# A change to a kernel

A Trainium2 kernel in Tile. Each change is traced through the code before it is run; then its result is given, and at the end why.

## The inputs

From the reference program:

~~~python
D_MODEL = 1024
BATCH = 1
SEQ = 512
DEPTH = 2
GRID_W = 64
CTX_LEN = 256
ROPE_THETA = 10000.0
NORM_EPS = 1e-6
SUBLN_EPS = 1e-5
LN_EPS = 1e-5
Q_BLOCK = 128
A_GROUPS = 8
A_WIDTH = D_MODEL // 2
A_GROUP_DIM = A_WIDTH // A_GROUPS
A_CHUNK = 128
B_HEADS = 4
B_HEAD_DIM = 64
B_V_DIM = 2 * B_HEAD_DIM
B_WIDTH = B_HEADS * B_V_DIM
B_QK = B_HEADS * 2 * B_HEAD_DIM
EVEN_IN = 3 * A_WIDTH + 2 * B_QK + 2 * B_WIDTH
EVEN_MIX = A_WIDTH + B_WIDTH
EVEN_SPLITS = (A_WIDTH, 2 * A_WIDTH, 3 * A_WIDTH, 3 * A_WIDTH + B_QK,
               3 * A_WIDTH + 2 * B_QK, 3 * A_WIDTH + 2 * B_QK + B_WIDTH)
C_HEADS = 8
C_NOPE = 128
C_ROPE = 64
C_V = 128
C_Q_RANK = 256
C_KV_RANK = 128
C_WIDTH = C_HEADS * C_V
ODD_IN = C_Q_RANK + C_KV_RANK + C_ROPE + C_WIDTH
ODD_SPLITS = (C_Q_RANK, C_Q_RANK + C_KV_RANK, C_Q_RANK + C_KV_RANK + C_ROPE)
N_EVEN = (DEPTH + 1) // 2
N_ODD = DEPTH // 2
kernel_name = 'hybrid_gmlp_diffattn_mla_prefix_dit'
F32 = jnp.float32
~~~

The reference program's inputs, by name, type and shape:

~~~text
x: float32 [1, 512, 1024]
c: float32 [1, 1024]
ctx: float32 [1, 256, 1024]
c_ctx: float32 [1024]
norm_w: float32 [2, 1024]
ada_w: float32 [2, 1024, 3072]
ada_b: float32 [2, 3072]
even_w_in: float32 [1, 1024, 3584]
a_ws: float32 [1, 8, 128, 128]
a_bs: float32 [1, 8, 128]
a_ln_w: float32 [1, 512]
a_ln_b: float32 [1, 512]
b_lq1: float32 [1, 64]
b_lk1: float32 [1, 64]
b_lq2: float32 [1, 64]
b_lk2: float32 [1, 64]
b_subln_w: float32 [1, 128]
even_w_out: float32 [1, 1024, 1024]
odd_w_in: float32 [1, 1024, 1472]
c_q_norm_w: float32 [1, 256]
c_wq_b: float32 [1, 256, 1536]
c_kv_norm_w: float32 [1, 128]
c_wkv_b: float32 [1, 128, 2048]
odd_w_out: float32 [1, 1024, 1024]
final_w: float32 [1024]
~~~

## The kernel

This version passes the check below.

~~~python
import math
from contextlib import ExitStack, contextmanager, nullcontext
import numpy as np
import concourse.bass as bass
import concourse.tile as tile
from concourse import mybir
from concourse.masks import make_identity
from concourse._compat import with_exitstack
F32 = mybir.dt.float32
F32R = mybir.dt.float32r
AF = mybir.ActivationFunctionType
ALU = mybir.AluOpType
AX = mybir.AxisListType
PSUM = bass.MemoryType.PSUM
P = 128
D = 1024
NL = 512
NC_ = 256
NT = 768
LAM_INIT = 0.8 - 0.6 * math.exp(-0.3 * 0)
ROT = [i ^ 16 for i in range(32)]
NO_SYNC = mybir.DependencyInfo(mybir.DependencyClass.NoSync, mybir.DependencyReason.DATA)
C_SCALE = 192.0 ** -0.5
@with_exitstack
def tile_backbone(ctx: ExitStack, tc: tile.TileContext, a: dict, out: bass.AP):
    nc = tc.nc
    PE, ACT, DVE, POOL, SP = nc.tensor, nc.scalar, nc.vector, nc.gpsimd, nc.sync
    cst = ctx.enter_context(tc.tile_pool(name="cst", bufs=1))
    wp = ctx.enter_context(tc.tile_pool(name="wp", bufs=3))
    sp = ctx.enter_context(tc.tile_pool(name="sp", bufs=2))
    ps_mm = ctx.enter_context(tc.tile_pool(name="ps_mm", bufs=2, space=PSUM))
    ps_s = ctx.enter_context(tc.tile_pool(name="ps_s", bufs=2, space=PSUM))
    ps_t = ctx.enter_context(tc.tile_pool(name="ps_t", bufs=2, space=PSUM))
    n_ = [0]
    def nm(s):
        n_[0] += 1
        return f"{s}_{n_[0]}"
    def pool(name, side):
        return tc.alloc_tile_pool(name=name, bufs=1, side=side, reuse_waits="tile")
    def til(pl, shape, dt, tag, bufs=1):
        return pl.tile(shape, dt, tag=tag, name=nm(tag), bufs=bufs)
    def mm_ps():
        return ps_mm.tile([P, 512], F32, tag="mm", name=nm("mm"))
    def tr_ps():
        return ps_t.tile([P, 512], F32, tag="tr", name=nm("tr"))
    def small(n=8):
        return sp.tile([P, n], F32, tag=f"s{n}", name=nm("s"), bufs=12 if n == 8 else 2)
    def split(src, h, l, scale=None, eng=None):
        if scale is None:
            ACT.activation(h, src, AF.Copy)
            (eng or DVE).tensor_tensor(l, src, h.bitcast(F32), op=ALU.subtract)
        else:
            ACT.activation(h, src, AF.Copy, scale=scale)
            DVE.scalar_tensor_tensor(l, src, scale, h.bitcast(F32), op0=ALU.mult, op1=ALU.subtract)
    def silu2(dst, src):
        ACT.activation(dst, src, AF.Tanh, scale=0.5)
        DVE.scalar_tensor_tensor(dst, dst, 1.0, src, op0=ALU.add, op1=ALU.mult)
    def mm3(ps, lhs, rhs, first, last):
        (lh, ll), (rh, rl) = lhs, rhs
        PE.matmul(ps, lh, rh, start=first, stop=False)
        PE.matmul(ps, lh, rl, start=False, stop=False)
        PE.matmul(ps, ll, rh, start=False, stop=last)
    @contextmanager
    def in_order(*engines):
        traced = nc.cur_bb.bb.instructions
        n = len(traced)
        yield
        last = {}
        for i in traced[n:]:
            if i.engine in [e.engine for e in engines]:
                if i.engine in last:
                    tc.add_manual_dep(i, last[i.engine], NO_SYNC, reason="in_order")
                last[i.engine] = i.name
    def const(name, shape):
        t = cst.tile(shape, F32, name=name + "_sb")
        SP.dma_start(t, a[name])
        return t
    def fill(pl, tag, n):
        pl.tile([P, n], F32, tag=tag, name=tag)
    fill(cst, "fill0", 96)
    ident = cst.tile([P, P], F32, name="ident")
    cvec = const("cvec", [P, 8, 2])
    fill(cst, "fill1", 64)
    fill(sp, "fill3", 64)
    p_xt = pool("xt", "left")
    p_mix = pool("mix", "left")
    p_bg = pool("bg", "left")
    p_fill = pool("fill", "right")
    fill(p_fill, "fill2", 136)
    p_in = pool("in", "right")
    xq = [til(p_in, [P, 6, 256], F32, "x", 4) for _ in range(4)]
    def load_x(j, t0, n):
        SP.dma_start(xq[j][:, t0:t0 + n, :], a["x"][j][:, t0:t0 + n, :])
    def load_raw(src):
        raw = wp.tile([P, 1024], F32, tag="raw", name=nm("wr"), bufs=2)
        SP.dma_start(raw, src)
        return raw
    def load_ada(n, pl, bufs):
        res = []
        for c in range(4):
            w = til(pl, [P, 2, 512], F32, "ada", bufs)
            SP.dma_start(w, a["ada"][n, c].rearrange("p (k n) -> p k n", k=2))
            res.append(w)
        return res
    for j in range(4):
        load_x(j, 0, 4)
    adab = const("adab", [P, 2, 6, 4])
    normw = const("normw", [P, 2, 8])
    wch = a["ew"]
    w0 = load_raw(wch[0])
    adaw = [load_ada(0, p_in, 12)]
    for j in range(4):
        load_x(j, 4, 2)
    adaw.append(load_ada(1, p_in, 12))
    make_identity(nc, ident)
    ones = cst.tile([P, 1], F32, name="ones")
    DVE.memset(ones, 1.0)
    mhalf = cst.tile([P, 32], F32, name="mhalf")
    DVE.memset(mhalf, -0.5)
    def rsqrt(dst, src, n):
        return POOL.tensor_tensor(dst, src, mhalf[:, :n], op=ALU.pow)
    c32 = til(p_bg, [P, 8, 32], F32, "c32")
    POOL.memset(c32, 0.0)
    ACT.activation(c32[:, :, :2], cvec, AF.Silu)
    AD = cst.tile([P, 2, 6, 4, 2], F32, name="AD")
    gT = cst.tile([P, 2, 8, 2], F32, name="gT")
    adab1 = cst.tile([P, 2, 4, 2], F32, name="adab1")
    def shift_of(li, kt, v):
        return AD[:, li, kt // 2, kt % 2, v:v + 1]
    def ada_chunk(li, j, ws):
        ps = tr_ps()
        for kt in range(8):
            for b in range(4):
                PE.matmul(ps[32 * b:32 * b + 32, :P], c32[:, kt, :], ws[kt // 2][:, kt % 2, b * P:(b + 1) * P],
                          start=kt == 0, stop=kt == 7)
        row = til(p_bg, [P, P], F32, "arow", 2)
        DVE.tensor_copy(row, ps[:, :P])
        ps = tr_ps()
        PE.transpose(ps[:, :P], row, ident)
        r = ps[:, :P].rearrange("p (b v) -> p b v", b=4)[:, :, :2]
        def wide(x):
            n = x.shape[1]
            return x.unsqueeze(2).to_broadcast([P, n, 2])
        if j < 4:
            DVE.tensor_tensor(AD[:, li, j, :2, :], r[:, :2], wide(adab[:, li, j, :2]), op=ALU.add)
            g = gT[:, li, 2 * j:2 * j + 2, :]
            DVE.tensor_tensor(g, r[:, 2:], wide(adab1[:, li, j, :]), op=ALU.add)
            DVE.tensor_tensor(g, g, wide(normw[:, li, 2 * j:2 * j + 2]), op=ALU.mult)
        else:
            DVE.tensor_tensor(AD[:, li, j, :, :], r, wide(adab[:, li, j, :]), op=ALU.add)
    ada_rest = [(0, 4), (0, 5)] + [(1, j) for j in range(6)]
    ada_loaded = []
    def ada_ahead():
        if len(ada_loaded) < 8:
            li, j = ada_rest[len(ada_loaded)]
            ada_loaded.append((li, j, load_ada(6 * li + j, p_a, 7)))
    ada_done = [0]
    def ada_step():
        if ada_done[0] < 8:
            ada_chunk(*ada_loaded[ada_done[0]])
            ada_done[0] += 1
            ada_ahead()
    def gate_rows(g, li, v):
        for j in range(2):
            ps = tr_ps()
            for b in range(4):
                PE.transpose(ps[:, b * P:(b + 1) * P], AD[:, li, 4 + j, b, v:v + 1].to_broadcast([P, P]), ident)
            DVE.tensor_scalar(g[:, j * 512:(j + 1) * 512], ps, 0.5, None, op0=ALU.mult)
    def ssq_quarter(xt, acc, j, t0, n):
        for t in range(t0, t0 + n):
            jk = sp.tile([P, 256], F32, tag="junk", name=nm("junk"))
            ACT.activation(jk, xt[:, t, :], AF.Square, accum_out=acc[:, t * 4 + j:t * 4 + j + 1])
    def rstd_of(acc, t0, n, marks=None):
        s = small(8)
        DVE.tensor_reduce(s[:, :n], acc[:, t0 * 4:(t0 + n) * 4].rearrange("p (t j) -> p t j", j=4), axis=AX.X, op=ALU.add)
        r = small(8)
        m = DVE.tensor_scalar(s[:, :n], s[:, :n], 1.0 / D, 1e-6, op0=ALU.mult, op1=ALU.add)
        p = rsqrt(r[:, :n], s[:, :n], n)
        if marks is not None:
            marks += [m.ins, p.ins]
        return r
    def rows_of(pl, r, n):
        rb = til(pl, [P, n * P], F32, f"rb{n}")
        ps = tr_ps()
        for t in range(n):
            PE.transpose(ps[:, t * P:(t + 1) * P], r[:, t:t + 1].to_broadcast([P, P]), ident)
        DVE.tensor_copy(rb, ps[:, :n * P])
        return rb
    def modulate(pl, li, xt, j, rb, xh, xl, v):
        t0, n = ((0, 4), (4, 2))[v]
        cols = slice(t0 * P, (t0 + n) * P)
        for i in range(2):
            kt = 2 * j + i
            ps = tr_ps()
            for t in range(n):
                PE.transpose(ps[:, t * P:(t + 1) * P], xt[:, t0 + t, i * P:(i + 1) * P], ident)
            m = til(pl, [P, NL], F32, "xm", 2)[:, :n * P]
            DVE.scalar_tensor_tensor(m, ps[:, :n * P], gT[:, li, kt, v:v + 1], rb, op0=ALU.mult, op1=ALU.mult)
            ACT.activation(xh[:, i, cols], m, AF.Identity, bias=shift_of(li, kt, v), scale=1.0)
            DVE.scalar_tensor_tensor(xl[:, i, cols], m, shift_of(li, kt, v), xh[:, i, cols].bitcast(F32),
                                     op0=ALU.add, op1=ALU.subtract)
    def load_w(src, pl=None, nb=0, eng=POOL, tags=("wo", "wo"), after=None):
        raw = load_raw(src)
        with tc.issue_after(after) if after else nullcontext():
            return split_w(raw, pl, nb, eng, tags)
    def split_w(raw, pl=None, nb=0, eng=POOL, tags=("wo", "wo")):
        if pl is None:
            h, l = (wp.tile([P, 1024], F32R, tag="w" + s, name=nm("w" + s)) for s in "hl")
        else:
            h, l = (til(pl, [P, 1024], F32R, t, nb) for t in tags)
        split(raw, h, l, eng=eng)
        return h, l
    def load_w256(srcs, pl=None, nb=0, eng=POOL, after=None):
        return [[x.rearrange("p (k n) -> p k n", k=4) for x in load_w(s, pl, nb, eng, after=after)] for s in srcs]
    def proj_tok(XT, w, pairs, evac):
        for p in pairs:
            ps = mm_ps().rearrange("p (i n) -> p i n", i=2)
            for i in range(2):
                t = 2 * p + i
                for kt in range(8):
                    XH, XL = XT[kt // 2]
                    s = (slice(None), kt % 2, slice(t * P, (t + 1) * P))
                    wh, wl = w[kt // 4]
                    mm3(ps[:, i, :], (XH[s], XL[s]), (wh[:, kt % 4, :], wl[:, kt % 4, :]), kt == 0, kt == 7)
            evac(p, ps)
    def proj_feat(XT, w, spans):
        h, l = (x.rearrange("p (k n) -> p k n", k=8) for x in w)
        res = []
        for t0, n in spans:
            ps = mm_ps()
            for kt in range(8):
                XH, XL = XT[kt // 2]
                s = (slice(None), kt % 2, slice(t0, t0 + n))
                mm3(ps[:, :n], (h[:, kt, :], l[:, kt, :]), (XH[s], XL[s]), kt == 0, kt == 7)
            res.append(ps[:, :n])
        return res
    SPANS = ((0, NL), (NL, NC_))
    def rope(pl, raw, dst):
        sh = til(pl, [P, NL], F32, "sh")
        DVE.stream_shuffle(sh, raw, ROT)
        POOL.tensor_tensor(dst, raw, cos, op=ALU.mult)
        POOL.tensor_tensor(sh, sh, sin, op=ALU.mult)
        DVE.tensor_tensor(dst, dst, sh, op=ALU.add)
    def half(r0):
        return slice(r0, r0 + 64)
    def stack_q(pl, q, n):
        qs = til(pl, [P, 2, n], F32R, "qs", 2)
        for m in range(2):
            a_, b_ = half(64 * m), half(64 - 64 * m)
            ACT.activation(qs[a_, m, :], q[a_, :n], AF.Copy)
            DVE.tensor_tensor(qs[b_, m, :], q[a_, :n], qs[a_, m, :].bitcast(F32), op=ALU.subtract)
        return qs
    def softmax_exp(S, e, sm, col, K):
        nmx = small(8)
        v = S if K == NT else S[:, :1, :]
        w = 384 if K == NT else 256
        DVE.tensor_reduce(nmx[:, :1], v[:, :, :w], axis=AX.XY, op=ALU.max, negate=True)
        ACT.activation(e.rearrange("p (c k) -> p c k", k=w), v[:, :, :w], AF.Exp, bias=nmx[:, :1],
                       scale=1.0, accum_out=sm[:, col:col + 1])
    def s_chunks(K):
        return ((0, 0, 384), (1, 384, 384)) if K == NT else ((0, NL, 256),)
    acc = small(24)
    def ssq_vector(j, t):
        jk = til(p_in, [P, 256], F32, "jk", 2)
        DVE.scalar_tensor_tensor(jk, xq[j][:, t, :], 1.0, xq[j][:, t, :], op0=ALU.mult, op1=ALU.mult,
                                 accum_out=acc[:, t * 4 + j:t * 4 + j + 1])
    for j in range(4):
        ssq_quarter(xq[j], acc, j, 0, 2)
        for t in range(2, 4):
            ssq_vector(j, t)
    marks = []
    rs = [rstd_of(acc, 0, 4, marks)]
    POOL.tensor_scalar(adab1, adab[:, :, :4, 2:], 1.0, None, op0=ALU.add)
    with tc.issue_after(marks[1]):
        ws_in = [split_w(w0)]
    def normalise(j, v):
        t0, n = ((0, 4), (4, 2))[v]
        for t in range(n):
            x_ = xq[j][:, t0 + t, :]
            ACT.activation(x_, x_, AF.Copy, scale=rs[v][:, t:t + 1])
    def modulate_in(j, v, i, xh, xl):
        t0, n = ((0, 4), (4, 2))[v]
        cols = slice(t0 * P, (t0 + n) * P)
        kt = 2 * j + i
        ps = tr_ps()[:, :n * P]
        for t in range(n):
            PE.transpose(ps[:, t * P:(t + 1) * P], xq[j][:, t0 + t, i * P:(i + 1) * P], ident)
        m = til(p_in, [P, NL], F32, "xm", 2)[:, :n * P]
        g = gT[:, 0, kt, v:v + 1]
        h = ACT.activation(xh[:, i, cols], ps, AF.Identity, bias=shift_of(0, kt, v), scale=g)
        if v == 0:
            DVE.tensor_scalar(m, ps, g, shift_of(0, kt, v), op0=ALU.mult, op1=ALU.add)
        else:
            ACT.activation(m, ps, AF.Identity, bias=shift_of(0, kt, v), scale=g)
        DVE.tensor_tensor(xl[:, i, cols], m, xh[:, i, cols].bitcast(F32), op=ALU.subtract)
        return h
    avb = [mm_ps() for _ in range(2)]
    for _ in range(2):
        S = ps_s.tile([P, 2, 512], F32, tag="S", name=nm("S"))
        avb += [S[:, c, :] for c in range(2)]
    XT = [tuple(til(p_xt, [P, 2, NT], F32R, f"x{s}{j}") for s in "hl") for j in range(4)]
    def adapt(j):
        ada_chunk(0, j, adaw[j])
        for v in range(2):
            for i in range(2):
                modulate_in(j, v, i, *XT[j])
    def av_part(j, w, ts):
        xh, xl = XT[j]
        wh, wl = w
        for t in ts:
            for i in range(2):
                s = (slice(None), i, slice(t * P, (t + 1) * P))
                mm3(avb[t], (xh[s], xl[s]), (wh[:, i, :], wl[:, i, :]), j == 0 and i == 0, j == 3 and i == 1)
    normalise(0, 0)
    ada_chunk(0, 0, adaw[0])
    for i in range(2):
        modulate_in(0, 0, i, *XT[0])
    for q in range(4):
        ssq_quarter(xq[q], acc, q, 4, 1)
        ssq_vector(q, 5)
    rs.append(rstd_of(acc, 4, 2))
    normalise(0, 1)
    for i in range(2):
        modulate_in(0, 1, i, *XT[0])
    for j in range(4):
        if j < 3:
            for v in range(2):
                normalise(j + 1, v)
        w = [x.rearrange("p (k n) -> p k n", k=2) for x in ws_in[j]]
        av_part(j, w, range(4))
        if j < 3:
            ws_in.append(load_w(wch[j + 1]))
            if j < 2:
                adaw.append(load_ada(j + 2, p_in, 12))
            adapt(j + 1)
        av_part(j, w, range(4, 6))
    p_in.release()
    p_a = pool("pa", "right")
    cos = const("cos", [P, NL])
    sin = const("sin", [P, NL])
    absT = const("absT", [P, 8])
    subw = const("subw", [P, 1])
    lnwb = til(p_a, [P, 2, 512], F32, "lnwb")
    SP.dma_start(lnwb, a["lnwb"])
    DVE.tensor_scalar(subw, subw, 1.0 - LAM_INIT, None, op0=ALU.mult)
    gav = [til(p_a, [P, 512], F32, "gav", 6) for _ in range(6)]
    for t in range(6):
        ACT.activation(gav[t], avb[t], AF.Gelu)
    vnh, vnl = (til(p_a, [P, 6, 512], F32R, "vn" + s) for s in "hl")
    mv = til(p_a, [P, 64, 2], F32, "mv")[:, :6, :]
    for t in range(6):
        st = small(8)
        DVE.bn_stats(st[:, :6], gav[t])
        DVE.bn_aggr(mv[:, t, :], st[:, :6])
    lrs = small(8)
    lva = small(8)
    DVE.tensor_scalar(lva[:, :6], mv[:, :, 1], 1e-5, None, op0=ALU.add)
    rsqrt(lrs[:, :6], lva[:, :6], 6)
    for t in range(6):
        v = gav[t]
        DVE.tensor_scalar(v, v, mv[:, t, 0:1], lrs[:, t:t + 1], op0=ALU.subtract, op1=ALU.mult)
        DVE.tensor_tensor(v, v, lnwb[:, 0, :], op=ALU.mult)
        DVE.tensor_tensor(v, v, lnwb[:, 1, :], op=ALU.add)
        split(v, vnh[:, t, :], vnl[:, t, :])
    ada_ahead()
    ada_ahead()
    au = [til(p_mix, [P, 6, 256], F32, "au", 2) for _ in range(2)]
    for b in range(2):
        def ev(p, ps, b=b):
            ACT.activation(au[b][:, 2 * p:2 * p + 2, :], ps, AF.Gelu)
            ada_step()
        proj_tok(XT, load_w256(wch[4 + 2 * b:6 + 2 * b], *((p_a, 8) if b else ())), range(3), ev)
    wsh, wsl = (x.rearrange("p (g n) -> p g n", g=8) for x in load_w(a["wsT"], p_a, 8))
    for g in range(8):
        ps = mm_ps()
        o = ps[:, :384].rearrange("p (t n) -> p t n", t=6)
        s = (slice(None), slice(None), slice(g * 64, (g + 1) * 64))
        mm3(o, (wsh[:, g, :], wsl[:, g, :]), (vnh[s], vnl[s]), True, True)
        u = au[g // 4][:, :, (g % 4) * 64:(g % 4 + 1) * 64]
        DVE.scalar_tensor_tensor(u, o, absT[:, g:g + 1], u,
                                 op0=ALU.add, op1=ALU.mult)
    for b in range(2):
        def ev(p, ps, b=b):
            z = sp.tile([P, 2, 256], F32, tag="z", name=nm("z"))
            ACT.activation(z, ps, AF.Silu)
            ada_step()
            POOL.tensor_tensor(au[b][:, 2 * p:2 * p + 2, :], au[b][:, 2 * p:2 * p + 2, :], z, op=ALU.mult)
        proj_tok(XT, load_w256(wch[8 + 2 * b:10 + 2 * b], p_a, 8), range(3), ev)
    p_a.release()
    p_b = pool("pb", "right")
    nlam = cst.tile([P, 1], F32, name="nlam")
    lqk = sp.tile([P, 4, 64], F32, tag="junk", name="lqk")
    SP.dma_start(lqk, a["lqk"])
    lpr = sp.tile([P, 2, 64], F32, tag="junk", name="lpr")
    DVE.tensor_tensor(lpr, lqk[:, 0::2, :], lqk[:, 1::2, :], op=ALU.mult)
    lsum = small(8)
    DVE.tensor_reduce(lsum[:, :2], lpr, axis=AX.X, op=ALU.add)
    ob = []
    late = []
    KL = til(p_b, [P, 2, NT], F32R, "kl")
    fill(p_b, "fill4", 16)
    for m in range(2):
        POOL.memset(KL[half(64 - 64 * m), m, :].bitcast(F32), 0.0)
    def diff_head(h, V):
        qr = til(p_b, [P, NT], F32, "qr", 2)
        raw = til(sp, [P, NL], F32, "z", 2)
        pl, pc = proj_feat(XT, load_w(wch[16 + 2 * h]), SPANS)
        evac = ACT.activation(raw, pl, AF.Copy, scale=0.125)
        if h == 0:
            with tc.issue_after(evac.ins):
                ACT.activation(lsum[:, 2:4], lsum[:, :2], AF.Exp)
            DVE.tensor_tensor(nlam, lsum[:, 3:4], lsum[:, 2:3], op=ALU.subtract)
            DVE.tensor_scalar(nlam, nlam, -LAM_INIT, None, op0=ALU.add)
        ACT.activation(qr[:, NL:], pc, AF.Copy, scale=0.125)
        rope(p_b, raw, qr[:, :NL])
        QS = stack_q(p_b, qr, NT)
        if h == 0:
            fill(p_b, "fill5", 112)
        kr = til(p_b, [P, NT], F32, "qr", 2)
        raw = til(sp, [P, NL], F32, "z", 2)
        pl, pc = proj_feat(XT, load_w(wch[17 + 2 * h]), SPANS)
        ACT.activation(raw, pl, AF.Copy)
        ACT.activation(kr[:, NL:], pc, AF.Copy)
        rope(p_b, raw, kr[:, :NL])
        KS = til(p_b, [P, 2, NT], F32R, "ks", 2)
        for m in range(2):
            a_, b_ = half(64 * m), half(64 - 64 * m)
            ACT.activation(KS[a_, m, :], kr[a_, :], AF.Copy)
            ACT.activation(KS[b_, m, :], kr[a_, :], AF.Copy)
            DVE.tensor_tensor(KL[a_, m, :], kr[a_, :], KS[a_, m, :].bitcast(F32), op=ALU.subtract)
        if late:
            late.pop()()
        sums = small(8)
        for pair in range(3):
            K = NT if pair < 2 else NC_
            kts = list(range(6)) if pair < 2 else [4, 5]
            es = []
            for i in range(2):
                qt = 2 * pair + i
                e0, e1 = (til(p_b, [P, K], F32, "e", 6) for _ in range(2))
                sm = small(8)
                qs = slice(qt * P, (qt + 1) * P)
                for m in range(2):
                    S = ps_s.tile([P, 2, 512], F32, tag="S", name=nm("S"))
                    for c, k0, n in s_chunks(K):
                        PE.matmul(S[:, c, :n], QS[:, m, qs], KS[:, m, k0:k0 + n], start=True, stop=False)
                    for c, k0, n in s_chunks(K):
                        PE.matmul(S[:, c, :n], QS[:, m, qs], KL[:, m, k0:k0 + n], start=False, stop=True)
                    softmax_exp(S, (e0, e1)[m], *((sm, 0) if m else (sums, qt)), K)
                w1 = small(8)
                DVE.reciprocal(w1[:, 0:1], sm[:, 0:1])
                DVE.scalar_tensor_tensor(w1[:, 1:2], sums[:, qt:qt + 1], nlam, w1[:, 0:1], op0=ALU.mult, op1=ALU.mult)
                DVE.scalar_tensor_tensor(e0, e1, w1[:, 1:2], e0, op0=ALU.mult, op1=ALU.add)
                es.append(e0)
            ah, al = [], []
            for j in range(len(kts) // 2):
                ps = tr_ps()
                for i in range(2):
                    for q in range(2):
                        PE.transpose(ps[:, i * 256 + q * P:i * 256 + (q + 1) * P],
                                     es[q][:, (2 * j + i) * P:(2 * j + i + 1) * P], ident)
                pv = ps.rearrange("p (i n) -> p i n", i=2)
                ah.append(til(p_b, [P, 2, 256], F32R, "ah", 3))
                al.append(til(p_b, [P, 2, 256], F32R, "al", 3))
                split(pv, ah[j], al[j])
            ps = tr_ps()
            for j, kt in enumerate(kts):
                s = (slice(None), kt, slice((h % 2) * P, (h % 2 + 1) * P))
                mm3(ps[:, :256], (V[0][s], V[1][s]), (ah[j // 2][:, j % 2, :], al[j // 2][:, j % 2, :]), j == 0, j == len(kts) - 1)
            ACT.activation(ob[h // 2][:, h % 2, pair * 256:(pair + 1) * 256], ps[:, :256], AF.Copy)
        o = ob[h // 2][:, h % 2, :]
        sq = til(p_b, [P, NT], F32, "e", 6)
        ACT.activation(sq, o, AF.Square)
        ps = tr_ps()
        for t in range(6):
            PE.matmul(ps[:, t:t + 1], sq[:, t * P:(t + 1) * P], ones, start=True, stop=True)
        r = small(8)
        rq = small(8)
        DVE.scalar_tensor_tensor(rq[:, :6], sums[:, :6], 1e-5, sums[:, :6], op0=ALU.mult, op1=ALU.mult)
        DVE.scalar_tensor_tensor(r[:, :6], ps[:, :6], 1.0 / 128, rq[:, :6], op0=ALU.mult, op1=ALU.add)
        rsqrt(r[:, :6], r[:, :6], 6)
        def scale_rows():
            for t0, n in ((0, 4), (4, 2)):
                ps = tr_ps()
                for t in range(n):
                    PE.transpose(ps[:, t * P:(t + 1) * P], r[:, t0 + t:t0 + t + 1].to_broadcast([P, P]), ident)
                s = slice(t0 * P, (t0 + n) * P)
                DVE.scalar_tensor_tensor(o[:, s], o[:, s], subw, ps[:, :n * P], op0=ALU.mult, op1=ALU.mult)
        late.append(scale_rows)
    for hp in range(2):
        V = tuple(til(p_b, [P, 6, 256], F32R, "v", 4) for _ in range(2))
        def ev(p, ps, V=V):
            split(ps, V[0][:, 2 * p:2 * p + 2, :], V[1][:, 2 * p:2 * p + 2, :])
        proj_tok(XT, load_w256(wch[12 + 2 * hp:14 + 2 * hp]), range(3), ev)
        ob.append(til(p_mix, [P, 2, NT], F32, "ob", 2))
        for h in (2 * hp, 2 * hp + 1):
            diff_head(h, V)
    p_b.release()
    p_res = pool("res", "right")
    p_mt = pool("mt", "right")
    MT = [None] * 4
    xres = []
    for b in range(2):
        MT[b] = tuple(til(p_mt, [P, 2, NT], F32R, "mt", 8) for _ in range(2))
        for i in range(2):
            for t0, n in ((0, 4), (4, 2)):
                ps = tr_ps()
                for t in range(n):
                    PE.transpose(ps[:, t * P:(t + 1) * P], au[b][:, t0 + t, i * P:(i + 1) * P], ident)
                s = slice(t0 * P, (t0 + n) * P)
                split(ps[:, :n * P], MT[b][0][:, i, s], MT[b][1][:, i, s], scale=2.0)
    late.pop()()
    gate0 = [til(p_mt, [P, D], F32, "gate", 2) for _ in range(2)]
    for v in range(2):
        gate_rows(gate0[v], 0, v)
    for hp in range(2):
        MT[2 + hp] = tuple(til(p_mt, [P, 2, NT], F32R, "mt", 8) for _ in range(2))
        for i in range(2):
            h = 2 * hp + i
            o = ob[hp][:, i, :]
            for (t0, n), ps in zip(SPANS, proj_feat(XT, load_w(wch[24 + h]), SPANS)):
                z = sp.tile([P, 512], F32, tag="z", name=nm("z"))
                silu2(z[:, :n], ps)
                s = slice(t0, t0 + n)
                DVE.tensor_tensor(o[:, s], o[:, s], z[:, :n], op=ALU.mult)
                split(o[:, s], MT[2 + hp][0][:, i, s], MT[2 + hp][1][:, i, s])
    fill(p_mt, "fill6", 16)
    for j in range(4):
        t = til(p_res, [P, 6, 256], F32, "xr", 4)
        SP.dma_start(t, a["x"][j])
        xres.append(t)
    acc = small(24)
    p_bg.release()
    p_mix.release()
    p_xt.release()
    p_wo = pool("wo", "right")
    def even_out(j, w, pairs):
        def ev(p, ps):
            y = sp.tile([P, 2, 256], F32, tag="z", name=nm("y"))
            g = gate0[p // 2][:, j * 256:(j + 1) * 256].unsqueeze(1).to_broadcast([P, 2, 256])
            DVE.tensor_tensor(y, ps, g, op=ALU.mult)
            x_ = xres[j][:, 2 * p:2 * p + 2, :]
            DVE.tensor_tensor(x_, x_, y, op=ALU.add)
            ssq_quarter(xres[j], acc, j, 2 * p, 2)
        proj_tok(MT, w, pairs, ev)
    for j in range(2):
        even_out(j, load_w256(a["ewo"][2 * j:2 * j + 2], eng=DVE), range(3))
    wo = [load_w256(a["ewo"][2 * j:2 * j + 2], p_wo, 8, DVE) for j in (2, 3)]
    fill(p_wo, "fill7", 48)
    for j in (2, 3):
        even_out(j, wo[j - 2], range(2))
    p_xt = pool("xt1", "left")
    p_n = pool("n1", "left")
    XT = [tuple(til(p_xt, [P, 2, NT], F32R, f"x{s}{j}") for s in "hl") for j in range(4)]
    wod = []
    for c in range(4):
        raw = wp.tile([P, 2, 448], F32, tag="raw", name=nm("wr"), bufs=2)
        SP.dma_start(raw, a["owa"][c].rearrange("p (k n) -> p k n", n=448))
        h, l = (wp.tile([P, 2, 448], F32R, tag="w" + s, name=nm("w" + s)) for s in "hl")
        split(raw, h, l, eng=POOL)
        wod.append((h, l))
    def low_rank(v, kts):
        t0, n, c0 = ((0, 4, 0), (4, 2, 192))[v]
        for kt in kts:
            XH, XL = XT[kt // 2]
            wh, wl = wod[kt // 2]
            for t in range(n):
                s = (slice(None), kt % 2, slice((t0 + t) * P, (t0 + t + 1) * P))
                mm3(banks[t0 + t][:, c0:448], (XH[s], XL[s]), (wh[:, kt % 2, c0:], wl[:, kt % 2, c0:]), kt == 0, kt == 7)
    r = rstd_of(acc, 0, 4)
    even_out(2, wo[0], range(2, 3))
    rb = rows_of(p_n, r, 4)
    for j in range(4):
        if j == 2:
            even_out(3, wo[1], range(2, 3))
        modulate(p_n, 1, xres[j], j, rb, *XT[j], 0)
    S = [ps_s.tile([P, 2, 512], F32, tag="S", name=nm("S")) for _ in range(2)]
    banks = [s_[:, c, :] for s_ in S for c in range(2)]
    r = rstd_of(acc, 4, 2)
    low_rank(0, range(0, 4))
    rb = rows_of(p_n, r, 2)
    for j in range(4):
        modulate(p_n, 1, xres[j], j, rb, *XT[j], 1)
    banks += [mm_ps(), mm_ps()]
    low_rank(0, range(4, 6))
    low_rank(1, range(0, 6))
    for v in (1, 0):
        low_rank(v, range(6, 8))
    p_n.release()
    p_wo.release()
    p_mt.release()
    p_ol = pool("ol", "right")
    p_r = pool("r1", "left")
    cqw = const("cqw", [P, 2])
    ckw = const("ckw", [P, 1])
    cr = til(p_r, [P, 6, 448], F32, "cr")
    krt = til(p_r, [P, NT], F32, "krt")
    Vp = tuple(til(p_ol, [P, 6, P], F32R, f"vp{s}") for s in "hl")
    Kp = tuple(til(p_ol, [P, NT], F32R, f"kp{s}") for s in "hl")
    KR = tuple(til(p_ol, [P, NT], F32R, f"kr{s}") for s in "hl")
    fill(p_ol, "fill8", 16)
    CQ = [tuple(til(p_ol, [P, NL], F32R, f"cq{s}{i}") for s in "hl") for i in range(2)]
    def rows_done(v):
        t0, n, c0 = ((0, 4, 0), (4, 2, 192))[v]
        cq, ckv, kr = cr[:, :, :256], cr[:, :, 256:384], cr[:, :, 384:448]
        st = small(8)
        for t in range(n):
            jk = sp.tile([P, 256], F32, tag="junk", name=nm("junk"))
            ACT.activation(jk[:, :P], ckv[:, t0 + t, :], AF.Square, accum_out=st[:, t:t + 1])
            if c0 == 0:
                jk = sp.tile([P, 256], F32, tag="junk", name=nm("junk"))
                if t < 2:
                    ACT.activation(jk, cq[:, t, :], AF.Square, accum_out=st[:, n + t:n + t + 1])
                else:
                    DVE.scalar_tensor_tensor(jk, cq[:, t, :], 1.0, cq[:, t, :], op0=ALU.mult, op1=ALU.mult,
                                             accum_out=st[:, n + t:n + t + 1])
        m = 2 * n if c0 == 0 else n
        DVE.tensor_scalar(st[:, :n], st[:, :n], 1.0 / 128, 1e-6, op0=ALU.mult, op1=ALU.add)
        if c0 == 0:
            DVE.tensor_scalar(st[:, n:m], st[:, n:m], 1.0 / 256, 1e-6, op0=ALU.mult, op1=ALU.add)
        rsqrt(st[:, :m], st[:, :m], m)
        yield
        if c0 == 0:
            for t in range(n):
                DVE.tensor_scalar(cq[:, t, :], cq[:, t, :], st[:, n + t:n + t + 1], C_SCALE, op0=ALU.mult, op1=ALU.mult)
            for i in range(2):
                ps = tr_ps()
                for t in range(4):
                    PE.transpose(ps[:, t * P:(t + 1) * P], cq[:, t, i * P:(i + 1) * P], ident)
                split(ps, CQ[i][0], CQ[i][1], scale=cqw[:, i:i + 1])
        for t in range(n):
            DVE.tensor_scalar(ckv[:, t0 + t, :], ckv[:, t0 + t, :], st[:, t:t + 1], None, op0=ALU.mult)
        yield
        split(ckv[:, t0:t0 + n, :], Vp[0][:, t0:t0 + n, :], Vp[1][:, t0:t0 + n, :])
        s = slice(t0 * P, (t0 + n) * P)
        ps = tr_ps()
        for t in range(n):
            PE.transpose(ps[:, t * P:(t + 1) * P], ckv[:, t0 + t, :], ident)
        split(ps[:, :n * P], Kp[0][:, s], Kp[1][:, s], scale=ckw)
        ps = tr_ps()
        for t in range(n):
            PE.transpose(ps[:64, t * P:(t + 1) * P], kr[:, t0 + t, :], ident)
        ACT.activation(krt[:64, s], ps[:64, :n * P], AF.Copy)
        DVE.tensor_copy(krt[64:, s], ps[:64, :n * P])
        if c0 == 0:
            krr = til(p_r, [P, NL], F32, "krr")
            rope(p_r, krt[:, s], krr)
            split(krr, KR[0][:, s], KR[1][:, s])
        else:
            split(krt[:, s], KR[0][:, s], KR[1][:, s])
    zT = []
    def gate_steps(hs):
        for h in hs:
            if h % 2 == 0:
                zT.append(til(p_ol, [P, 2, NL], F32, "zT", 4))
            tags = (("qs", "qs"), ("qn", "qn"))
            w = load_w(a["owz"][h], p_ol, 2, eng=DVE, tags=tags[h]) if h < 2 else load_w(a["owz"][h], eng=DVE)
            wh, wl = (x.rearrange("p (k n) -> p k n", k=8) for x in w)
            ps = mm_ps()
            for kt in range(8):
                XH, XL = XT[kt // 2]
                s = (slice(None), kt % 2, slice(0, NL))
                mm3(ps, (wh[:, kt, :], wl[:, kt, :]), (XH[s], XL[s]), kt == 0, kt == 7)
                if kt == 7:
                    silu2(zT[h // 2][:, h % 2, :], ps)
                yield
    def head_gates(hs):
        for _ in gate_steps(hs):
            pass
    def steps(g, n):
        for _ in range(n):
            next(g, None)
    def load_qk():
        wqT = [til(p_ol, [P, 4, 256], F32, "zT", 4) for _ in range(2)]
        for i in range(2):
            SP.dma_start(wqT[i], a["wqT"][i].rearrange("p (h n) -> p h n", h=4))
        wkT = til(p_ol, [P, 8, P], F32, "zT", 4)
        SP.dma_start(wkT, a["wkT"].rearrange("p (h n) -> p h n", h=8))
        return wqT, wkT
    for t in (4, 5, 0, 1, 2, 3):
        cut = 256 if t > 3 else 0
        DVE.tensor_copy(cr[:, t, cut:], banks[t][:, cut:448])
    rows = [rows_done(v) for v in range(2)]
    gates = gate_steps(range(2))
    with in_order(PE):
        next(rows[0])
        next(rows[1])
        steps(gates, 11)
        next(rows[0])
        qk = load_qk()
        steps(gates, 2)
        next(rows[0], None)
        steps(gates, 2)
        next(rows[1])
        next(rows[1], None)
        steps(gates, 16)
    wqT, wkT = qk
    fill(p_ol, "fill9", 112)
    WQ = []
    for i in range(2):
        WQ.append(tuple(til(p_ol, [P, 8, P], F32R, f"wqk{s}{i}") for s in "hl"))
        S = ps_s.tile([P, 2, 512], F32, tag="S", name=nm("S"))
        for hq in range(2):
            ps = S[:, hq, :]
            for k in range(4):
                h = 4 * hq + k
                PE.matmul(ps[:, k * P:(k + 1) * P], wqT[h // 4][:, h % 4, i * P:(i + 1) * P], wkT[:, h, :],
                          start=True, stop=True)
            pv = ps.rearrange("p (k n) -> p k n", k=4)
            split(pv, WQ[i][0][:, 4 * hq:4 * hq + 4, :], WQ[i][1][:, 4 * hq:4 * hq + 4, :])
    p_r.release()
    head_gates(range(2, 6))
    wv = tuple(x.rearrange("p (h n) -> p h n", h=8) for x in load_w(a["wv"], eng=DVE))
    wqr = tuple(x.rearrange("p (k n) -> p k n", k=2) for x in load_w(a["wqr"], eng=DVE))
    def rope_queries(hp):
        ps = mm_ps()
        for i in range(2):
            s = (slice(None), i, slice(hp * P, (hp + 1) * P))
            mm3(ps, (wqr[0][s], wqr[1][s]), CQ[i], i == 0, i == 1)
        raw = til(sp, [P, NL], F32, "z", 2)
        ACT.activation(raw, ps, AF.Copy)
        qrt = til(p_ol, [P, NL], F32, "qr")
        rope(p_ol, raw, qrt)
        return stack_q(p_ol, qrt, NL)
    def latent_queries(h):
        ps = mm_ps()
        for i in range(2):
            mm3(ps, (WQ[i][0][:, h, :], WQ[i][1][:, h, :]), CQ[i], i == 0, i == 1)
        QN = til(p_ol, [P, 2, NL], F32R, "qn", 2)
        split(ps, QN[:, 0, :], QN[:, 1, :])
        return QN
    QRs = [rope_queries(0)]
    QNs = [latent_queries(0)]
    head_gates((6, 7))
    p_xt.release()
    p_mc = pool("mc", "left")
    p_c2 = pool("pc2", "left")
    MC = [tuple(til(p_mc, [P, 2, NL], F32R, "mc", 8) for _ in range(2)) for _ in range(4)]
    def score_step(h, pair, q):
        m = h % 2
        QR, QN = QRs[h // 2], QNs[h]
        qs = slice((2 * pair + q) * P, (2 * pair + q + 1) * P)
        S = ps_s.tile([P, 2, 512], F32, tag="S", name=nm("S"))
        for c, k0, n in s_chunks(NT):
            ks = slice(k0, k0 + n)
            o = S[:, c, :n]
            PE.matmul(o, QR[:, m, qs], KR[0][:, ks], start=True, stop=False)
            mm3(o, (QN[:, 0, qs], QN[:, 1, qs]), (Kp[0][:, ks], Kp[1][:, ks]), False, False)
        for c, k0, n in s_chunks(NT):
            ks = slice(k0, k0 + n)
            PE.matmul(S[:, c, :n], QR[:, m, qs], KR[1][:, ks], start=False, stop=True)
        e = til(p_c2, [P, NT], F32, "e", 4)
        if h + pair + q == 0:
            fill(p_c2, "fill10", 96)
        sm = small(8)
        softmax_exp(S, e, sm, 0, NT)
        r = small(8)
        DVE.reciprocal(r[:, :1], sm[:, :1])
        late_c.append(ACT.activation(e, e, AF.Copy, scale=r[:, :1]).ins)
        return e
    def value_steps(h, pair, es, osp):
        ah, al = [], []
        for j in range(3):
            ps = tr_ps()
            for i in range(2):
                for q in range(2):
                    PE.transpose(ps[:, i * 256 + q * P:i * 256 + (q + 1) * P],
                                 es[q][:, (2 * j + i) * P:(2 * j + i + 1) * P], ident)
            pv = ps.rearrange("p (i n) -> p i n", i=2)
            ah.append(til(p_c2, [P, 2, 256], F32R, "ah", 5))
            al.append(til(p_c2, [P, 2, 256], F32R, "al", 5))
            split(pv, ah[j], al[j])
            yield
        ps = mm_ps()
        for kt in range(6):
            mm3(ps[:, :256], (Vp[0][:, kt, :], Vp[1][:, kt, :]), (ah[kt // 2][:, kt % 2, :], al[kt // 2][:, kt % 2, :]), kt == 0, kt == 5)
        s = slice(pair * 256, (pair + 1) * 256)
        split(ps[:, :256], osp[:, 0, s], osp[:, 1, s], scale=ckw)
        yield
    def head_out(h, osp):
        ps = mm_ps()
        mm3(ps, (wv[0][:, h, :], wv[1][:, h, :]), (osp[:, 0, :], osp[:, 1, :]), True, True)
        y = sp.tile([P, 512], F32, tag="z", name=nm("y"))
        DVE.tensor_tensor(y, ps, zT[h // 2][:, h % 2, :], op=ALU.mult)
        split(y, MC[h // 2][0][:, h % 2, :NL], MC[h // 2][1][:, h % 2, :NL])
    late_c = []
    steps_, osps, es = {}, {}, {}
    for n in range(18):
        h, pair = divmod(n, 2)
        if n < 16:
            if pair == 0:
                osps[h] = til(p_c2, [P, 2, NL], F32R, "op", 2)
            es[n] = [score_step(h, pair, 0)]
        if 1 <= n < 17:
            steps_[n - 1] = value_steps((n - 1) // 2, (n - 1) % 2, es[n - 1], osps[(n - 1) // 2])
            steps(steps_[n - 1], 2)
        if n < 16:
            es[n].append(score_step(h, pair, 1))
        if n > 1:
            steps(steps_[n - 2], 1)
        if 1 <= n < 17:
            steps(steps_[n - 1], 1)
        if n < 16:
            if pair == 0 and h < 7:
                QNs.append(latent_queries(h + 1))
            if pair == 1 and h % 2 == 0 and h < 6:
                QRs.append(rope_queries(h // 2 + 1))
            if n == 12:
                owo0 = load_w256(a["owo"][0:2], after=late_c[-1])
        if n > 2 and n % 2 == 1:
            head_out((n - 3) // 2, osps[(n - 3) // 2])
    p_c2.release()
    p_ol.release()
    p_wo = pool("wo1", "right")
    gate1, finw = (til(p_wo, [P, D], F32, "gate", 2) for _ in range(2))
    gate_rows(gate1, 1, 0)
    SP.dma_start(finw, a["finw"])
    acc = small(24)
    yt = [til(p_wo, [P, D], F32, "yt", 4) for _ in range(4)]
    def odd_out(j, w, ts):
        c = slice(j * 256, (j + 1) * 256)
        for t in ts:
            ps = mm_ps()[:, :256]
            for h in range(8):
                MH, ML = MC[h // 2]
                s = (slice(None), h % 2, slice(t * P, (t + 1) * P))
                wh, wl = w[h // 4]
                mm3(ps, (MH[s], ML[s]), (wh[:, h % 4, :], wl[:, h % 4, :]), h == 0, h == 7)
            x_ = xres[j][:, t, :]
            y = sp.tile([P, 256], F32, tag="z", name=nm("y"))
            DVE.tensor_tensor(y, ps, gate1[:, c], op=ALU.mult)
            DVE.tensor_tensor(x_, x_, y, op=ALU.add)
            jk = sp.tile([P, 256], F32, tag="junk", name=nm("junk"))
            ACT.activation(jk, x_, AF.Square, accum_out=acc[:, t * 4 + j:t * 4 + j + 1])
            (POOL if j < 2 else DVE).tensor_tensor(yt[t][:, c], x_, finw[:, c], op=ALU.mult)
    odd_out(0, owo0, range(4))
    wo = [load_w256(a["owo"][2 * j:2 * j + 2], p_wo, 12, DVE) for j in range(1, 4)]
    fill(p_wo, "fill11", 32)
    odd_out(1, wo[0], range(4))
    for t in range(4):
        for j in (2, 3):
            odd_out(j, wo[j - 1], (t,))
        rs = rstd_of(acc, t, 1)
        DVE.tensor_scalar(yt[t][:, :640], yt[t][:, :640], rs[:, :1], None, op0=ALU.mult)
        ACT.activation(yt[t][:, 640:], yt[t][:, 640:], AF.Copy, scale=rs[:, :1])
        SP.dma_start(out[t * P:(t + 1) * P, :], yt[t])
    p_wo.release()
    p_mc.release()
    p_res.release()
    p_fill.release()
def _rope_tables():
    inv = np.float32(10000.0) ** (-np.arange(0, 32, 2, dtype=np.float32) / np.float32(32))
    tok = np.arange(NL)
    ang_r = (tok // 64).astype(np.float32)[:, None] * inv[None, :]
    ang_c = (tok % 64).astype(np.float32)[:, None] * inv[None, :]
    ang = np.concatenate([ang_r, ang_r, ang_c, ang_c], axis=-1)
    sign = np.where((np.arange(64) % 32) < 16, -1.0, 1.0).astype(np.float32)
    cos, sin = np.cos(ang).astype(np.float32), np.sin(ang).astype(np.float32) * sign
    return np.ascontiguousarray(np.tile(cos.T, (2, 1))), np.ascontiguousarray(np.tile(sin.T, (2, 1)))
def _chunks(w, cols, nk):
    K, N = w.shape
    v = w.reshape(K // (P * nk), nk, P, N // cols, cols)
    return v.transpose(3, 0, 2, 1, 4).reshape(-1, P, nk * cols)
def _layout(i):
    A = {k: np.asarray(v) for k, v in i.items()}
    r = {}
    x = np.concatenate([A["x"][0], A["ctx"][0]], 0)
    r["x"] = x.reshape(6, P, 4, 256).transpose(2, 1, 0, 3)
    c = np.stack([A["c"][0], A["c_ctx"]], 0)
    r["cvec"] = c.reshape(2, 8, P).transpose(2, 1, 0)
    r["normw"] = A["norm_w"].reshape(2, 8, P).transpose(2, 0, 1)
    ada, adab = [], []
    for li in range(2):
        W = A["ada_w"][li].T
        for j in range(6):
            if j < 4:
                rows = np.r_[j * 256:(j + 1) * 256, D + j * 256:D + (j + 1) * 256]
            else:
                rows = np.arange(2 * D + (j - 4) * 512, 2 * D + (j - 3) * 512)
            ada.append(W[rows].reshape(4, P, D))
            adab.append(A["ada_b"][li][rows])
    r["ada"] = np.stack([w.reshape(512, 4, 2, P).transpose(1, 3, 2, 0).reshape(4, P, 1024) for w in ada])
    r["adab"] = np.stack(adab).reshape(2, 6, 4, P).transpose(3, 0, 1, 2)
    r["cos"], r["sin"] = _rope_tables()
    r["absT"] = A["a_bs"][0].T
    r["subw"] = A["b_subln_w"][0][:, None]
    lqk = np.stack([A["b_lq1"][0], A["b_lk1"][0], A["b_lq2"][0], A["b_lk2"][0]])
    r["lqk"] = np.broadcast_to(lqk, (P, 4, 64))
    r["lnwb"] = np.broadcast_to(np.stack([A["a_ln_w"][0], A["a_ln_b"][0]]), (P, 2, 512))
    w = A["even_w_in"][0]
    au, av, az = w[:, :512], w[:, 512:1024], w[:, 1024:1536]
    bq, bk, bv, bz = w[:, 1536:2048], w[:, 2048:2560], w[:, 2560:3072], w[:, 3072:]
    qk = np.stack([_chunks(bq, 128, 8), _chunks(bk, 128, 8)], 1).reshape(8, P, 1024)
    r["ew"] = np.concatenate([_chunks(av, 512, 2), _chunks(au, 256, 4), _chunks(az, 256, 4), _chunks(bv, 256, 4),
                              qk, _chunks(bz, 128, 8)])
    r["wsT"] = A["a_ws"][0].transpose(2, 0, 1).reshape(P, 1024)
    r["ewo"] = _chunks(A["even_w_out"][0], 256, 4)
    o = A["odd_w_in"][0]
    owa = o[:, :448].reshape(8, P, 448).transpose(1, 0, 2)
    r["owa"] = owa.reshape(P, 4, 896).transpose(1, 0, 2)
    r["owz"] = _chunks(o[:, 448:], 128, 8)
    wq = A["c_wq_b"][0].reshape(256, 8, 192)
    r["wqT"] = wq[:, :, :128].transpose(2, 1, 0).reshape(P, 2, 1024).transpose(1, 0, 2)
    r["wqr"] = wq[:, :, 128:].reshape(2, P, 512).transpose(1, 0, 2).reshape(P, 1024)
    wkv = A["c_wkv_b"][0].reshape(128, 8, 256)
    r["wkT"] = wkv[:, :, :128].transpose(2, 1, 0).reshape(P, 1024)
    r["wv"] = wkv[:, :, 128:].reshape(P, 1024)
    r["cqw"] = A["c_q_norm_w"][0].reshape(2, P).T
    r["ckw"] = A["c_kv_norm_w"][0][:, None]
    r["owo"] = _chunks(A["odd_w_out"][0], 256, 4)
    r["finw"] = np.broadcast_to(A["final_w"], (P, D))
    return {k: np.ascontiguousarray(v, dtype=np.float32) for k, v in r.items()}
def kernel(**inputs):
    import concourse.bacc as bacc
    from concourse.bass_utils import run_bass_kernel_spmd
    arrays = _layout(inputs)
    nc = bacc.Bacc("TRN2", target_bir_lowering=False, num_devices=1, dynamic_dma_scratch_size=1024)
    aps = {k: nc.dram_tensor("in_" + k, v.shape, F32, kind="ExternalInput").ap() for k, v in arrays.items()}
    out = nc.dram_tensor("out_dram", (NL, D), F32, kind="ExternalOutput").ap()
    with tile.TileContext(nc) as tc:
        tile_backbone(tc, aps, out)
    r = run_bass_kernel_spmd(nc, [{"in_" + k: v for k, v in arrays.items()}], core_ids=[0])
    return np.asarray(r.results[0]["out_dram"]).reshape(1, NL, D)
~~~

## The check

Each version is built for the chip and then run in the instruction-level simulator with its race detector on. The run must end, and the outputs must be finite and agree with the reference within bounds. A version can fail by a data race, a semaphore race, a deadlock, NaN or inf, wrong values, a read of memory that it has not written, or a refusal by the build. The simulator fills memory that was never written with NaN and refuses most reads of bytes that still belong to an earlier tile. Tile gives a tile its slot at its first write; tiles of one tag take their slots in the order in which the code first writes them, while other ready work may be reordered; a deadlock over slots is found when the kernel is built. The race detector takes semaphore waits and drains, with what follows from them, as order. Queue order serves between TensorE's matmuls and transposes, except in the row-tile case below; on another engine it does not order a compute instruction's write after an earlier compute instruction's read, whatever the distance. It also counts as data races, when nothing orders them, two engines on one PSUM bank and 32-partition quadrant, reads included; two matmuls from different row tiles of one tiling mode into one bank and quadrant; and two Pool instructions in which different Q7 cores both read or both write the same 16 partitions, the cores being counted from each operand's start partition. A wait on an engine's compute instruction covers its earlier compute instructions. Most reads of SBUF or PSUM bytes last written under another tensor's name are refused, padding included.

## Change 1, to the kernel above

~~~diff
--- before.py
+++ after.py
@@ -81,7 +81,7 @@
     ident = cst.tile([P, P], F32, name="ident")
     cvec = const("cvec", [P, 8, 2])
     fill(cst, "fill1", 64)
-    fill(sp, "fill3", 64)
+    fill(sp, "fill3", 52)
     p_xt = pool("xt", "left")
     p_mix = pool("mix", "left")
     p_bg = pool("bg", "left")
@@ -127,7 +127,18 @@
     adab1 = cst.tile([P, 2, 4, 2], F32, name="adab1")
     def shift_of(li, kt, v):
         return AD[:, li, kt // 2, kt % 2, v:v + 1]
-    def ada_chunk(li, j, ws):
+    def wide(x, nv=2):
+        return x.unsqueeze(2).to_broadcast([P, x.shape[1], nv])
+    def ada_bias(li, j, r):
+        nv = r.shape[2]
+        if j < 4:
+            DVE.tensor_tensor(AD[:, li, j, :2, :], r[:, :2], wide(adab[:, li, j, :2]), op=ALU.add)
+            g = gT[:, li, 2 * j:2 * j + 2, :]
+            DVE.tensor_tensor(g, r[:, 2:], wide(adab1[:, li, j, :]), op=ALU.add)
+            DVE.tensor_tensor(g, g, wide(normw[:, li, 2 * j:2 * j + 2]), op=ALU.mult)
+        else:
+            DVE.tensor_tensor(AD[:, li, j, :, :nv], r, wide(adab[:, li, j, :], nv), op=ALU.add)
+    def ada_chunk(j, ws):
         ps = tr_ps()
         for kt in range(8):
             for b in range(4):
@@ -137,29 +148,46 @@
         DVE.tensor_copy(row, ps[:, :P])
         ps = tr_ps()
         PE.transpose(ps[:, :P], row, ident)
-        r = ps[:, :P].rearrange("p (b v) -> p b v", b=4)[:, :, :2]
-        def wide(x):
-            n = x.shape[1]
-            return x.unsqueeze(2).to_broadcast([P, n, 2])
-        if j < 4:
-            DVE.tensor_tensor(AD[:, li, j, :2, :], r[:, :2], wide(adab[:, li, j, :2]), op=ALU.add)
-            g = gT[:, li, 2 * j:2 * j + 2, :]
-            DVE.tensor_tensor(g, r[:, 2:], wide(adab1[:, li, j, :]), op=ALU.add)
-            DVE.tensor_tensor(g, g, wide(normw[:, li, 2 * j:2 * j + 2]), op=ALU.mult)
-        else:
-            DVE.tensor_tensor(AD[:, li, j, :, :], r, wide(adab[:, li, j, :]), op=ALU.add)
-    ada_rest = [(0, 4), (0, 5)] + [(1, j) for j in range(6)]
+        ada_bias(0, j, ps[:, :P].rearrange("p (b v) -> p b v", b=4)[:, :, :2])
+    csb = til(p_bg, [P, 2, D], F32, "csb")
+    def lay_csb():
+        for c in range(2):
+            for v in range(2):
+                ps = tr_ps()
+                for k in range(4):
+                    PE.transpose(ps[:, k * P:(k + 1) * P], c32[:, 4 * c + k, v:v + 1].to_broadcast([P, P]), ident)
+                o = csb[:, v, c * 512:(c + 1) * 512]
+                if v:
+                    DVE.tensor_copy(o, ps)
+                else:
+                    ACT.activation(o, ps, AF.Copy)
+    ada_rest = [(li, j, b) for li, j in [(0, 4), (0, 5)] + [(1, j) for j in range(6)] for b in range(4)]
     ada_loaded = []
-    def ada_ahead():
-        if len(ada_loaded) < 8:
-            li, j = ada_rest[len(ada_loaded)]
-            ada_loaded.append((li, j, load_ada(6 * li + j, p_a, 7)))
-    ada_done = [0]
-    def ada_step():
-        if ada_done[0] < 8:
-            ada_chunk(*ada_loaded[ada_done[0]])
+    ada_done = [0, None]
+    def ada_ahead(n):
+        for _ in range(n):
+            k = len(ada_loaded)
+            if k < len(ada_rest):
+                w = til(p_a, [P, D], F32, "ada", 4)
+                SP.dma_start(w, a["adr"][k])
+                ada_loaded.append(w)
+    def ada_steps(n):
+        for _ in range(n):
+            k = ada_done[0]
+            if k == len(ada_rest):
+                return
+            li, j, b = ada_rest[k]
+            nv = 1 if (li, j // 4) == (1, 1) else 2
+            if b == 0:
+                ada_done[1] = sp.tile([P, 4, nv], F32, tag=f"ar{nv}", name=nm("ar"), bufs=2)
+            r, w = ada_done[1], ada_loaded[k]
+            for v in range(nv):
+                jk = w if v == nv - 1 else til(p_a, [P, D], F32, "ajk")
+                DVE.scalar_tensor_tensor(jk, w, 1.0, csb[:, v, :], op0=ALU.mult, op1=ALU.mult, accum_out=r[:, b, v:v + 1])
+            if b == 3:
+                ada_bias(li, j, r)
             ada_done[0] += 1
-            ada_ahead()
+            ada_ahead(1)
     def gate_rows(g, li, v):
         for j in range(2):
             ps = tr_ps()
@@ -300,7 +328,7 @@
         avb += [S[:, c, :] for c in range(2)]
     XT = [tuple(til(p_xt, [P, 2, NT], F32R, f"x{s}{j}") for s in "hl") for j in range(4)]
     def adapt(j):
-        ada_chunk(0, j, adaw[j])
+        ada_chunk(j, adaw[j])
         for v in range(2):
             for i in range(2):
                 modulate_in(j, v, i, *XT[j])
@@ -312,7 +340,8 @@
                 s = (slice(None), i, slice(t * P, (t + 1) * P))
                 mm3(avb[t], (xh[s], xl[s]), (wh[:, i, :], wl[:, i, :]), j == 0 and i == 0, j == 3 and i == 1)
     normalise(0, 0)
-    ada_chunk(0, 0, adaw[0])
+    lay_csb()
+    ada_chunk(0, adaw[0])
     for i in range(2):
         modulate_in(0, 0, i, *XT[0])
     for q in range(4):
@@ -362,14 +391,15 @@
         DVE.tensor_tensor(v, v, lnwb[:, 0, :], op=ALU.mult)
         DVE.tensor_tensor(v, v, lnwb[:, 1, :], op=ALU.add)
         split(v, vnh[:, t, :], vnl[:, t, :])
-    ada_ahead()
-    ada_ahead()
     au = [til(p_mix, [P, 6, 256], F32, "au", 2) for _ in range(2)]
     for b in range(2):
         def ev(p, ps, b=b):
             ACT.activation(au[b][:, 2 * p:2 * p + 2, :], ps, AF.Gelu)
-            ada_step()
-        proj_tok(XT, load_w256(wch[4 + 2 * b:6 + 2 * b], *((p_a, 8) if b else ())), range(3), ev)
+            ada_steps(2 * b)
+        w = load_w256(wch[4 + 2 * b:6 + 2 * b], *((p_a, 8) if b else ()))
+        if b == 0:
+            ada_ahead(4)
+        proj_tok(XT, w, range(3), ev)
     wsh, wsl = (x.rearrange("p (g n) -> p g n", g=8) for x in load_w(a["wsT"], p_a, 8))
     for g in range(8):
         ps = mm_ps()
@@ -383,9 +413,9 @@
         def ev(p, ps, b=b):
             z = sp.tile([P, 2, 256], F32, tag="z", name=nm("z"))
             ACT.activation(z, ps, AF.Silu)
-            ada_step()
+            ada_steps(4)
             POOL.tensor_tensor(au[b][:, 2 * p:2 * p + 2, :], au[b][:, 2 * p:2 * p + 2, :], z, op=ALU.mult)
-        proj_tok(XT, load_w256(wch[8 + 2 * b:10 + 2 * b], p_a, 8), range(3), ev)
+        proj_tok(XT, load_w256(wch[8 + 2 * b:10 + 2 * b], p_a, 8, DVE), range(3), ev)
     p_a.release()
     p_b = pool("pb", "right")
     nlam = cst.tile([P, 1], F32, name="nlam")
@@ -879,7 +909,8 @@
                 rows = np.arange(2 * D + (j - 4) * 512, 2 * D + (j - 3) * 512)
             ada.append(W[rows].reshape(4, P, D))
             adab.append(A["ada_b"][li][rows])
-    r["ada"] = np.stack([w.reshape(512, 4, 2, P).transpose(1, 3, 2, 0).reshape(4, P, 1024) for w in ada])
+    r["ada"] = np.stack([w.reshape(512, 4, 2, P).transpose(1, 3, 2, 0).reshape(4, P, 1024) for w in ada[:4]])
+    r["adr"] = np.concatenate(ada[4:])
     r["adab"] = np.stack(adab).reshape(2, 6, 4, P).transpose(3, 0, 1, 2)
     r["cos"], r["sin"] = _rope_tables()
     r["absT"] = A["a_bs"][0].T
~~~

### Trace

1. The hunks, in order.
- `fill(sp, "fill3", 52)`: 12 floats fewer in `sp`, two buffers.
- `wide` and `ada_bias(li, j, r)` are pulled out of `ada_chunk`. They write `AD`, `gT`, and take `nv` from `r`.
- `ada_chunk(j, ws)` now serves only layer 0, j below 4.
- `csb` [P,2,1024] in `p_bg`, filled by `lay_csb` through `ps_t` tag "tr".
- `ada_rest` now lists (li, j, b). `ada_ahead(n)` loads `a["adr"][k]` into tag "ada" with 4 slots in `p_a`. `ada_steps(n)` does DVE dot products into `ar2`/`ar1` tiles, with scratch `ajk`.
- `adapt` and the first `ada_chunk` call change signature, and `lay_csb()` is called before the latter.
- The two early `ada_ahead()` calls go. The `au` evacuation calls `ada_steps(2 * b)`, and `ada_ahead(4)` comes at b = 0.
- The `az` evacuation calls `ada_steps(4)`. Its weights split on DVE.
- `_layout`: `ada` keeps 4 chunks, and `adr` holds the rest.

2. Space in bytes for the `p_a` phase, with 32-byte padding. `cst` 6464, `wp` 32768, `sp` 7296 (fill3 448, s8 384, s24 192, junk 2048, z 4096, ar2 64, ar1 64), `p_xt` 49152, `p_mix` 24576, `p_bg` 1024 + 1024 + 8192 = 10240, `p_fill` 544. `p_a`: ada 16384, ajk 4096, lnwb 4096, gav 12288, vn 24576, mv 512, wo 32768 = 94720. The total is 225760. The Trainium skill gives 224 KiB = 229376 active bytes per partition. Less the 1024 of `dynamic_dma_scratch_size` this leaves about 228,200, so it fits by about 2,400.

3. The `p_b` phase now also carries `csb`. qr 6144, sh 2048, qs 12288, ks 12288, kl 6144, e 18432, ah and al 12288, v 24576, fills 512: 94720 again, hence the same 225760. In the `p_in` phase the right pool is x 24576, ada 49152, jk 2048, xm 4096 = 79872, which is smaller. After `p_bg.release()` the growth is gone.

4. Does `lay_csb` lay down the right values? The transpose of `c32[:, 4*c+k, v:v+1].to_broadcast([P, P])` gives row-constant data with column j = c[(4c+k)·128 + j]. Four of them fill 512 columns, so `csb[:, v, :]` is the vector of length 1024 on all partitions. `c32` is written by `POOL.memset` and the Silu before. Each "tr" tile is one whole bank, evacuated by a single engine, and Tile supplies the waits.

5. Host layout. `ada` holds 12 arrays [4,P,D], in the order (0,0)…(0,5),(1,0)…(1,5). `np.concatenate(ada[4:])` is 8·4 = 32 slabs of [P,1024], beginning with (0,4,b=0), which agrees with `ada_rest`. `load_ada` is called with n = 0, 1, then 2 and 3: in bounds of `ada[:4]`.

6. The dot product. `DVE.scalar_tensor_tensor(jk, w, 1.0, csb[:, v, :], ..., accum_out=r[:, b, v:v + 1])` has two SBUF inputs, both from partition 0, so no quadrant mismatch arises. For nv = 2, v = 0 writes `ajk` and v = 1 writes `w` over itself, after the first pass has read it. For nv = 1 the only pass is in place. Elementwise in place with identical patterns is one element read and the same element written; the two inputs rule out the two-port mode that makes overlap dangerous.

7. Can the 4 "ada" slots deadlock? `ada_ahead(4)` fills k = 0..3. Step k reads `w` and then loads slab k + 4 into the slot just released by step k. Loads and reads run in one order, so no cycle forms. `ajk`, with one slot, is touched by DVE alone, with Tile's tracking. `ar2` has two slots, each read by `ada_bias` at b = 3 before the second-next reuse.

8. `ada_bias` shapes. For j < 4, `r[:, :2]` is [P,2,2] against `wide` [P,2,2]. For (1,4), nv = 1: `AD[:, 1, 4, :, :1]`, r [P,4,1], `wide(..., 1)`. Only v = 0 of layer 1's gate is read, by `gate_rows(gate1, 1, 0)`, so leaving out v = 1 is harmless.

9. Does every slab get processed? `ada_rest` has 8 · 4 = 32 entries. The callers:
- `au`, b = 0: `ada_steps(0)` three times, 0 steps.
- `au`, b = 1: `ada_steps(2)` for p = 0, 1, 2, 6 steps, k = 0..5.
- `az`, b = 0: `ada_steps(4)` three times, 12 steps, k = 6..17.
- `az`, b = 1: another 12, k = 18..29.

The sum is 30. `proj_tok` calls `evac(p, ps)` once per pair and `range(3)` gives three. The later `ev` of V and of `even_out` call no `ada_steps`, and `p_a.release()` follows with nothing that drains the remainder.

10. Entries k = 30 and 31 are (1, 5, 2) and (1, 5, 3). Step k = 28 allocates the last `ar1` tile and writes b = 0; k = 29 writes b = 1. `if b == 3: ada_bias(li, j, r)` needs k = 31, so `ada_bias(1, 5, r)` is never emitted. The old code took one whole chunk per call, with 12 calls for 8 chunks, so it always finished.

11. Who else writes `AD[:, 1, 5]`? The only writers are the lines in `ada_bias`. `AD` is a `cst` tile without a memset, in a pool that is opened first and lives to the end, so its bytes have no earlier content. `gate_rows(gate1, 1, 0)` with j = 1 does `PE.transpose(..., AD[:, li, 4 + j, b, v:v + 1].to_broadcast([P, P]), ident)`, that is `AD[:, 1, 5, b, 0:1]` for b = 0..3: never written. The result would scale columns 512..1023 of the output through `gate1`.

12. Earlier readers: `gate_rows(gate0[v], 0, v)` reads (0,4) and (0,5), done by k = 7. `modulate` on layer 1 reads `shift_of(1, kt, v)` and `gT`, from chunks (1,0..3), done by k = 23. Those are covered. Slabs 30 and 31 are loaded and never read, which costs nothing in correctness.

13. The DVE split for `az` only moves a subtraction off Pool: a legal SBUF-to-SBUF op, with `h` written by ACT first.

14. Weighing: space, slots, layout and shapes close. The count of 30 against 32 does not depend on any schedule, so the second gate block of layer 1 is expected to be read unwritten at `gate_rows(gate1, 1, 0)`. With never-written memory holding NaN it would otherwise show as NaN in the output, but the first offence forecast is the read itself.

Verdict before the run: it reads memory that it has not written, or goes out of bounds (chance of passing: 3 in 100).

### Result

The version produced NaN or inf.

~~~text
NonfiniteError: tr_1346_7198 has 65536 nan elements, 100%
~~~

## Trying a fix

Steps 9 to 11 found it: 30 calls for 32 slabs, so `ada_bias(1, 5, r)` is missing. The message's 65536 elements are one [128, 512] "tr" tile, likely that of `gate_rows(gate1, 1, 0)` at j = 1: all four of its blocks come from `AD[:, 1, 5]`.

~~~diff
--- before.py
+++ after.py
@@ -417,4 +417,5 @@
             POOL.tensor_tensor(au[b][:, 2 * p:2 * p + 2, :], au[b][:, 2 * p:2 * p + 2, :], z, op=ALU.mult)
         proj_tok(XT, load_w256(wch[8 + 2 * b:10 + 2 * b], p_a, 8, DVE), range(3), ev)
+    ada_steps(len(ada_rest) - ada_done[0])
     p_a.release()
     p_b = pool("pb", "right")
~~~

The added call runs k = 30 and 31, whose slabs are already loaded, before `p_a` is released. Step 31 reaches b = 3 and writes `AD[:, 1, 5, :, :1]`, all that `gate_rows(gate1, 1, 0)` reads. `ada_ahead(1)` finds nothing left to load, and no tile or byte is added. What remains is a race or a wrong value that the NaN stopped short of; the shapes already ran for (1, 4). Chance of passing: 89 in 100.

The patched version passed the check.

The pass confirms that the two missing steps were the fault and that none hidden behind it fails the check; the patched version was not run on a chip. The patch cures it and keeps the change whole; only the last two steps run outside the evacuations. `ada_steps(3 * b)` in the `au` evacuation would cover all 32 steps too, since 9 + 24 = 33 (not run).

"30 calls": 12 calls, 30 steps. "all that `gate_rows(gate1, 1, 0)` reads": at j = 0 it also reads `AD[:, 1, 4]`.

## Why change 1 failed

The rule comes from the code: a gate block is written only at its chunk's fourth step, so all four steps of a gate chunk must come before the `gate_rows` that reads it. Before the change, spare `ada_step()` calls on whole chunks protected this.

A chip would be harmed too: layer 1's update of columns 512 to 1023 would be scaled by whatever those bytes hold, and `rstd_of` would carry that to every output column, perhaps without NaN (not run).

The trace in hindsight. Step 9 decided it with its count, and steps 10 and 11 followed it to the reader. Recounted, 225760, 94720 and 79872 hold.

Three steps were off. Step 3, "After `p_bg.release()` the growth is gone": that holds for `csb`, but `sp` keeps 64 bytes more to the end, since fill3 falls from 512 to 448 while ar2 and ar1 add 128. Step 11, "would scale columns 512..1023 of the output", is too narrow: `gate1` scales only what layer 1 adds to those columns, and `rstd_of(acc, t, 1)` then spreads it to the whole row. Step 14, "the first offence forecast is the read itself": the message reports no refused read but NaN in a PSUM tile, on the way to the output.

The patched version keeps `csb`, the 4 "ada" slots, the in-place products and the DVE split, so the doubts closed in steps 2 to 8 and 13 did not fail the check there.

To carry over. When whole-chunk work with spare calls is cut into finer steps run from evacuation callbacks, sum the steps over every caller and trip and compare the sum with the list's length; a shortfall leaves the last result unwritten for a distant reader.
